# A change to a kernel

A Trainium2 kernel in raw Bass. Each change is traced through the code before it is run; then its result is given, and at the end why.

## The inputs

From the reference program:

~~~python
D_MODEL = 1024
BATCH = 1
SEQ = 256
DEPTH = 1
NSA_HEADS = 8
NSA_KV_GROUPS = 2
NSA_HEADS_PER_GROUP = NSA_HEADS // NSA_KV_GROUPS
NSA_HEAD_DIM = 64
CMP_BLOCK = 32
CMP_STRIDE = 16
CMP_RATIO = CMP_BLOCK // CMP_STRIDE
CMP_HIDDEN = 256
SLC_BLOCK = 64
SLC_TOPK = 16
WINDOW = 512
Q_BLOCK = 128
GLA_HEADS = 4
GLA_KEY_DIM = 64
GLA_VAL_DIM = 128
GLA_RANK = 16
GLA_TAU = 16.0
GLA_CHUNK = 64
MOE_GROUPS = 4
MOE_EXPERTS_PER_GROUP = 8
MOE_N_EXPERTS = MOE_GROUPS * MOE_EXPERTS_PER_GROUP
MOE_TOPK = 2
MOE_D_FF = 512
ROPE_THETA = 10000.0
EPS = 1e-6
NEG_INF = -1e30
FORCED_SCORE = 1e4
NSA_Q_W = NSA_HEADS * NSA_HEAD_DIM
NSA_KV_W = NSA_KV_GROUPS * NSA_HEAD_DIM
GLA_QK_W = GLA_HEADS * GLA_KEY_DIM
GLA_V_W = GLA_HEADS * GLA_VAL_DIM
IN_SPLITS = (NSA_Q_W,) + (NSA_KV_W,) * 6 + (3 * NSA_HEADS, GLA_QK_W, GLA_QK_W, GLA_V_W, GLA_RANK, GLA_V_W, D_MODEL, D_MODEL)
IN_WIDTH = sum(IN_SPLITS)
DEPTH_2 = 2
GRID_W = 64
CTX_LEN = 256
NORM_EPS = 1e-6
HEAD_DIM = 64
A_HEADS = 8
def setup_inputs(seed=0):
    out = dict(first_inputs(seed))
    for name, value in second_inputs(seed + 1).items():
        if name != "x":
            out[name + "_2"] = value
    return out
def setup_inputs(seed=0):
    import zlib
    import numpy as np
    out = dict(_drawn_inputs(seed))
    spreads = {}
    factors = {'cmp_pos_k': 8.0,
     'cmp_b1_k': 8.0,
     'cmp_b2_k': 8.0,
     'cmp_pos_v': 3.959,
     'cmp_b1_v': 8.0,
     'cmp_b2_v': 5.321,
     'gla_norm_g': 3.635,
     'b_grp': 3.368,
     'b_exp': 6.514,
     'g_final': 2.736,
     'ada_b_2': 7.038,
     'norm_g_2': 8.0,
     'a_sink_2': 8.0,
     'b_q_norm_g_2': 8.0,
     'b_w_uq_2': 4.258,
     'b_kv_norm_g_2': 8.0,
     'c_rpb_2': 8.0}
    for name, (base, spread) in spreads.items():
        noise = np.random.default_rng([zlib.crc32(name.encode()), seed]).standard_normal(out[name].shape)
        drawn = base * np.exp(spread * noise) if base else spread * noise
        out[name] = __import__('jax').numpy.asarray(drawn.astype(out[name].dtype))
    for name, factor in factors.items():
        out[name] = (out[name] * factor).astype(out[name].dtype)
    return out
~~~

## The kernel

This version passes the check below. Parts that the changes do not touch are left out, as marked.

~~~python
from collections import namedtuple
from contextlib import ExitStack
import numpy as np
import concourse.bass as bass
from concourse import mybir
from concourse.alu_op_type import AluOpType as ALU
F32 = mybir.dt.float32
F32R = mybir.dt.float32r
I32 = mybir.dt.int32
U32 = mybir.dt.uint32
ACT = mybir.ActivationFunctionType
X = mybir.AxisListType.X
# ... lines 13 to 41 left out
        self.ps, self.full, self.evac = ps, full, evac
        self.n = [0] * len(ps)
        self.named = {}
    def take(self, ring, name):
        b = ring.next()
        self.n[b] += 1
        t = Use(self.ps[b], self.full[b], self.evac[b], self.n[b])
        self.named.setdefault(name, []).append(t)
        return t
    def __getitem__(self, name):
        return self.named[name]
class Ring:
    def __init__(self, *banks):
        self.banks, self.at = banks, 0
    def next(self):
        b = self.banks[self.at % len(self.banks)]
        self.at += 1
        return b
# ... lines 60 to 62 left out
class Steps:
    def __init__(self, e, sem):
        self.e, self.sem, self.n = e, sem, 0
    def did(self, ins):
        ins.then_inc(self.sem, 1)
        self.n += 1
# ... lines 69 to 93 left out
class Weights:
# ... lines 95 to 98 left out
        self.tiles, self.order, self.last, self.ahead_of = {}, [], {}, {}
        self.done, self.ends = {}, {}
    def take(self, name):
        key, src, i = (self.side, name), self.source[name.split("/")[-1]], self.ring.next()
        self.n[i] += 16
        self.tiles[key] = Tile(shaped(self.views[i], src.shape), src, self.sems[i], self.n[i], i)
        self.order.append(key)
        self.ahead_of[key], self.last[i] = self.last.get(i), key
# ... lines 107 to 121 left out
def build(nc, d, out):
    with ExitStack() as ctx:
# ... lines 124 to 128 left out
        def sb(name, shape, dt=F32):
            return ctx.enter_context(nc.sbuf_tensor(name, shape, dt))
        ps = [ctx.enter_context(nc.psum_tensor(f"ps{i}", [128, 512], F32)) for i in range(8)]
        bank = Banks(ps, [sem(f"full{i}") for i in range(8)], [sem(f"evac{i}") for i in range(8)])
# ... lines 133 to 143 left out
        ss = sb("ss", [128, 8])
# ... lines 145 to 147 left out
        xs = sb("xs", [128, 2, 1024])
# ... lines 149 to 172 left out
        uA, uB = (m(n, [128, 8, 256], F32R) for n in ("uA", "uB"))
# ... lines 174 to 188 left out
        qT = m("qT", [128, 4, 256])
# ... lines 190 to 260 left out
        kr = Am[:, :, :, :].rearrange("p h b t -> p (h b t)")[:, 0:1024].rearrange("p (i n a r) -> p i n a r", i=2, n=4, a=2)
        grows = grow[:, :, :].rearrange("p i (m n) -> p i m n", m=2)
        xsm = xs[:, :, :].rearrange("p i (m n) -> p i m n", m=2)
        Q, E, go = la, tmp, q
        hsum = bT[:, 0, :]
        vcd = xs[0:120, 0, 0:512]
# ... lines 267 to 271 left out
        A_, V_, G_ = (Steps(None, sem(f"{n}_step")) for n in ("act", "dve", "pool"))
# ... lines 273 to 313 left out
        class Split:
            def __init__(self, tag, ab):
                self.names, self.on_pool, self.ab = [], [], ab
# ... lines 317 to 322 left out
            def add(self, name, on_pool=False):
                if name not in self.names:
                    self.names.append(name)
                    self.on_pool.append(on_pool)
                    W[name]
                return self.names.index(name)
# ... lines 329 to 338 left out
        S1, S2 = Split("s1", ab0), Split("s2", ab1)
        def act_splits(e, sp, name, more=0):
            upto = min(sp.names.index(name) + 1 + more, len(sp.names))
            for j in range(sp.at.get("act", 0), upto):
                w = W[sp.names[j]]
                if j >= NAB:
                    e.wait_ge(*sp.done[j - NAB])
                e.wait_ge(w.full, w.n)
                e.activation(sp.a(j), w.v, ACT.Copy).then_inc(sp.whole, 1)
            sp.at["act"] = max(upto, sp.at.get("act", 0))
        def rest_splits(e, who, sp, name, more=0):
            upto = min(sp.names.index(name) + 1 + more, len(sp.names))
            for j in range(sp.at.get(who, 0), upto):
                if sp.on_pool[j] == (who == "pool"):
                    w = W[sp.names[j]]
                    e.wait_ge(sp.whole, j + 1)
                    e.tensor_tensor(sp.b(j), w.v, sp.a(j).bitcast(F32), ALU.subtract).then_inc(sp.parts[j % NAB], 1)
                    W.release(sp.names[j], sp.parts[j % NAB], j // NAB + 1)
            sp.at[who] = max(upto, sp.at.get(who, 0))
        def three(e, out_, l, r, start, stop):
# ... lines 359 to 366 stand in the diff
                sp.ready(e, j)
                for i in tiles:
                    t, ts = use_[i], slice(i * 128, (i + 1) * 128)
                    if c == 0:
                        free(e, t)
                    for k in range(2):
                        x = 2 * c + k
                        ins = three(e, t.ps[:, 0:cols], (A[:, x, ts], B[:, x, ts]), (a[:, k, 0:cols], b[:, k, 0:cols]), x == 0, x == 7)
                    if c == 3:
                        ins.then_inc(t.full, 1)
                if c < 3:
# ... lines 378 to 383 stand in the diff
                j = sp.add(f"{name}.{c}", c in on_pool)
                a, b = sp.a(j), sp.b(j)
                sp.ready(e, j)
                for x in range(4):
                    t, cs = use_[x], slice(x * 128, (x + 1) * 128)
                    if c == 0:
                        free(e, t)
                    for k in range(2):
                        n = 2 * c + k
                        ins = three(e, t.ps[:, 0:256], (a[:, k, cs], b[:, k, cs]), (A[:, n, :], B[:, n, :]), n == 0, n == 7)
                    if c == 3:
                        ins.then_inc(t.full, 1)
                if c < 3:
                    sp.gone(j, ins)
                else:
                    sp.done[j] = (t.full, t.n)
# ... lines 400 to 403 left out
        def pe_to_T(e, name, cols, nk, ring_, *need):
            for s, v in need:
                e.wait_ge(s, v)
            for k0 in range(0, nk, 4):
                t = bank.take(ring_, name)
                free(e, t)
                for k in range(min(4, nk - k0)):
                    ins = e.transpose(t.ps[:, k * 128:k * 128 + 128], cols(k0 + k), ident)
                ins.then_inc(t.full, 1)
        def blocks(t, n=4):
            return t.ps[:, 0:n * 128].rearrange("p (k t) -> p k t", k=n)
# ... lines 415 to 419 left out
        def pe_norm(e, name, i, diag_, need, ring_):
            e.wait_ge(*need)
            rv = h[:, i, :].rearrange("p (d k) -> p k d", k=8)
            for k0 in (0, 4):
                t = bank.take(ring_, name)
# ... lines 425 to 428 left out
        def dve_norm(e, name, n, a, b2=None):
            for k0 in (0, 4):
# ... lines 431 to 436 left out
                e.tensor_tensor(x, blocks(t), bc(a[:, k0:k0 + 4], 2, 128), ALU.mult).then_inc(t.evac, 1)
# ... lines 438 to 440 left out
        def act_norm(e, name, n, i, A, shifted):
            for k0 in (0, 4):
# ... lines 443 to 448 left out
                e.activation(A[:, k0:k0 + 4, i * 128:(i + 1) * 128], bT[:, (c - 1) % 3, :].rearrange("p (k t) -> p k t", k=4),
                             ACT.Copy).then_inc(upper, 1)
# ... lines 451 to 465 left out
        def pool_rsqrt(e, c0, n, need):
# ... lines 467 to 469 left out
            e.tensor_tensor(rs[:, c0:c0 + n], ss[:, c0:c0 + n], nhalf[:, 0:n], ALU.pow).then_inc(rooted, 1)
# ... lines 471 to 554 left out
        def act_attend(e, at):
            for step in range(at.n + 4):
# ... lines 557 to 579 left out
                if 0 <= i < at.n:
# ... lines 581 to 585 left out
                    e.activation(at.T[:, i % 3, 0:nk], t.ps[:, 0:nk], ACT.Copy).then_inc(t.evac, 1)
# ... lines 587 to 638 left out
        def act_modulations(e):
            for l in range(2):
                for c in range(6):
# ... lines 642 to 644 left out
                    e.activation(rt[:, 2 * (c % 2):2 * (c % 2) + 2, :].rearrange("p a b -> p (a b)"), t.ps[:, :], ACT.Copy).then_inc(t.evac, 1)
# ... lines 646 to 673 left out
        def pool_decayed(e):
# ... lines 675 to 697 left out
            e.tensor_tensor(rs[:, :], ss[:, :], nhalf[:, 0:8], ALU.pow).then_inc(go_root, 1)
        def act_decayed(e):
            for l in range(len(STEPS)):
                yield
                e.wait_ge(far, l + 1)
                e.activation(E[:, :, :], E[:, :, :], ACT.Exp).then_inc(decay, 1)
# ... lines 704 to 749 left out
        def dve_decayed(e):
# ... lines 751 to 776 left out
            for i in range(2):
                t = bank["gla_o"][i]
                e.wait_ge(t.full, t.n)
# ... lines 780 to 788 stand in the diff
            for i in range(2):
                gov = go[:, i, :].rearrange("p (h e) -> p h e", h=4)
                V_.did(e.tensor_tensor(gov, gov, bc(rs[:, 4 * i:4 * i + 4], 2, 128), ALU.mult))
                V_.after()
                e.tensor_tensor(go[:, i, :], go[:, i, :], gr[:, i, :], ALU.mult).then_inc(go_done, 1)
        kT_zero = sem("kT_zero")
        def nsa_units():
            for kind in (1, 2):
                for i in range(2):
                    for hh in range(8):
                        g, n = hh // 4, 128 * (i + 1)
                        c = 256 + (kind - 1) * 128 + g * 64
                        yield {"nk": n, "q": qT[:, hh // 2, i * 128:(i + 1) * 128], "k": [(0, n, kT[:, hh % 2, 2 * (kind - 1) + g, 0:n])],
# ... lines 802 to 834 left out
        def near_units():
            for hh in range(16):
                for i in range(2):
                    yield {"nk": 512, "q": qcT[:, hh % 2, hh // 2, i * 128:(i + 1) * 128],
# ... lines 839 to 841 left out
                           "out": xs[:, i, hh * 64:hh * 64 + 64], "join": ALU.mult}
# ... lines 843 to 851 left out
        yn_zero, kcT_zero, ones_set = sem("yn_zero"), sem("kcT_zero"), sem("ones_set")
        abs_a, soft_a, roped, pos_used = sem("abs_a"), sem("soft_a"), sem("roped"), sem("pos_used")
# ... lines 854 to 860 stand in the diff
        def emptied(name, i=-1):
            t = bank[name][i]
            return t.evac, t.n
        def pe_first(e):
# ... lines 865 to 871 left out
            for i in range(2):
                t, ts = bank.take(ALL, "sm"), slice(i * 128, (i + 1) * 128)
                free(e, t)
                for k in range(8):
                    ins = three(e, t.ps[:, 0:40], (uA[:, k, ts], uB[:, k, ts]), (a[:, k, :], b[:, k, :]), k == 0, k == 7)
                ins.then_inc(t.full, 1)
            S1.done[j] = (t.full, t.n)
            pe_linT(e, S1, "gqk", uA, uB)
# ... lines 880 to 885 left out
            pe_lin(e, S1, "gv", uA, uB, 512, range(2))
            pe_lin(e, S1, "q", uA, uB, 512, range(2))
            pe_lin(e, S1, "kv", uA, uB, 512, range(2))
            pe_linT(e, S1, "kvc", uA, uB)
            pe_lin(e, S1, "gr", uA, uB, 512, range(2))
            t = bank.take(ALL, "la")
            free(e, t)
            e.wait_ge(*emptied("alow"))
            for j in range(2):
# ... lines 895 to 901 stand in the diff
                for j in range(16):
                    w = W[f"w1{'kv'[m]}.{j // 4}"]
# ... lines 904 to 909 left out
                    for c in range(4):
                        W.release(f"w1k.{c}", pos_used, 1)
# ... lines 912 to 921 stand in the diff
                for c in range(2):
                    o = (2 * m + c) * 30
# ... lines 924 to 947 stand in the diff
            e.wait_ge(kcT_zero, 2)
            for x in bank["qT"]:
# ... lines 950 to 972 stand in the diff
            e.wait_ge(go_done, 2)
            for i in range(2):
                pe_to_T(e, "ynT", lambda k: yn[:, i, :].rearrange("p (d k) -> p k d", k=4)[:, k, :], 4, ALL)
# ... lines 976 to 983 stand in the diff
                        free(e, t)
                        if i == 0 and c == 0:
# ... lines 986 to 996 left out
            for i in range(2):
                pe_to_T(e, "mxT", lambda k: grow[:, i, :].rearrange("p (d k) -> p k d", k=8)[:, k, :], 8, ALL)
            for x in bank["mxT"]:
                e.wait_ge(x.evac, x.n)
            for c in range(2):
                pe_lin(e, S1, f"out{c}", uA, uB, 512, range(2))
        def act_evac(e, name, outs, f=ACT.Copy):
            for t, o in zip(bank[name], outs):
                if o is not None:
                    e.wait_ge(t.full, t.n)
                    e.activation(o, t.ps[0:o.shape[0], 0:o.shape[1]], f).then_inc(t.evac, 1)
        def act_lin(e, sp, name, outs=(), f=ACT.Copy, more=3):
            act_splits(e, sp, f"{name}.3", more)
            act_evac(e, name, outs, f)
        def act_upper(e, name, i, A, n0):
            for k0 in (0, 4):
                t = bank[name][n0 + k0 // 4]
                e.wait_ge(t.full, t.n)
                e.activation(A[:, k0:k0 + 4, i * 128:(i + 1) * 128], blocks(t), ACT.Copy).then_inc(upper_out, 1)
        upper_out = sem("upper_out")
        n_upper = Count()
        def dve_lower(e, name, i, A, B, n0):
            for k0 in (0, 4):
# ... lines 1020 to 1022 left out
                e.tensor_tensor(B[o], blocks(t), A[o].bitcast(F32), ALU.subtract).then_inc(t.evac, 1)
        def act_first(e):
# ... lines 1025 to 1028 left out
            act_norm(e, "norm0", 0, 0, uA, False)
            act_splits(e, S1, "sm")
            act_norm(e, "norm0", 1, 1, uA, False)
# ... lines 1032 to 1034 left out
            act_splits(e, S1, "sm", 2)
            for i in range(2):
                t = bank["sm"][i]
                e.wait_ge(t.full, t.n)
                e.activation(gate[:, i, :], t.ps[:, 0:24], ACT.Sigmoid)
                e.activation(low[:, i, :], t.ps[:, 24:40], ACT.Copy).then_inc(t.evac, 1)
            act_lin(e, S1, "gqk", [])
            act_evac(e, "alow", [alow[:, :]])
            act_lin(e, S1, "gv", [gv[:, 0, :], None])
            act_lin(e, S1, "q", [q[:, i, :] for i in range(2)])
            act_lin(e, S1, "kv", [kv[:, i, :] for i in range(2)])
            act_lin(e, S1, "kvc", [])
            act_lin(e, S1, "gr", [gr[:, i, :] for i in range(2)], ACT.Silu)
            e.wait_ge(abs_a, 1)
            A_.did(e.activation(tmp[:, :, :], tmp[:, :, :], ACT.Exp, scale=-1.0))
            A_.after()
            e.wait_ge(ones_set, 1)
            e.activation(tmp[:, :, :], tmp[:, :, :], ACT.Ln, bias=ones[:, 0:1]).then_inc(soft_a, 1)
            act_lin(e, S1, "m00", [grows[:, i, 0, :] for i in range(2)], more=0)
            t = bank["hsum"][0]
# ... lines 1055 to 1066 stand in the diff
                for c in range(2):
# ... lines 1068 to 1074 stand in the diff
                e.activation(pc, pc, ACT.Exp, scale=0.125).then_inc(c_exp, 1)
            for i in range(2):
# ... lines 1077 to 1085 stand in the diff
            e.wait_ge(t.full, t.n)
# ... lines 1087 to 1094 stand in the diff
                act_upper(e, "mxT", i, uA, 2 * i)
            act_lin(e, S1, "out0")
            act_lin(e, S1, "out1")
        def dve_lin(e, sp, name, outs=(), more=3):
            rest_splits(e, "dve", sp, f"{name}.3", more)
            for t, o in zip(bank[name], outs):
                if o is not None:
                    e.wait_ge(t.full, t.n)
                    e.tensor_copy(o, t.ps[:, 0:o.shape[1]]).then_inc(t.evac, 1)
        def rope_half(e, dst1, dst2, x1, x2, co, si, tmps, done=None):
            a, b, c, f = tmps
            V_.after()
# ... lines 1107 to 1109 left out
            V_.did(e.tensor_tensor(f, x1, si, ALU.mult))
            V_.after()
            e.tensor_tensor(dst1, a, b, ALU.subtract)
            ins = e.tensor_tensor(dst2, c, f, ALU.add)
            if done is None:
                V_.did(ins)
            else:
                ins.then_inc(done, 1)
        def own_half(e, dst, which, i, name, n=4):
            t = bank[name][i]
            e.wait_ge(t.full, t.n)
            for hp in range(2):
                o = slice(64 * hp, 64 * hp + 64)
                ins = e.tensor_copy(dst[o, hp, which, i * 128:(i + 1) * 128], blocks(t, n)[o])
            ins.then_inc(t.evac, 1)
        def chain(ins):
            V_.did(ins)
            V_.after()
        def dve_first(e):
# ... lines 1129 to 1151 left out
            rest_splits(e, "dve", S1, "sm", 2)
            dve_lin(e, S1, "gqk")
# ... lines 1154 to 1156 left out
            dve_lin(e, S1, "gv", [None, gv[:, 1, :]])
            dve_lin(e, S1, "q")
            dve_lin(e, S1, "kv")
            dve_lin(e, S1, "kvc")
# ... lines 1161 to 1172 left out
            dve_lin(e, S1, "gr")
# ... lines 1174 to 1179 left out
            e.scalar_tensor_tensor(out=tmp[:, :, :], in0=la[:, :, :], scalar=-1.0, in1=la[:, :, :], op0=ALU.mult, op1=ALU.max).then_inc(abs_a, 1)
            e.wait_ge(soft_a, 1)
            chain(e.scalar_tensor_tensor(out=la[:, :, :], in0=la[:, :, :], scalar=0.0, in1=tmp[:, :, :], op0=ALU.min, op1=ALU.subtract))
# ... lines 1183 to 1188 stand in the diff
                e.wait_ge(*emptied("kv", i))
                rope_half(e, qv[:, :, 0, :], qv[:, :, 1, :], qv[:, :, 0, :], qv[:, :, 1, :], bc(cos[:, i, :], 1, 8), bc(sin[:, i, :], 1, 8),
                          [rt[:, n, :].rearrange("p (h r) -> p h r", h=8) for n in range(4)])
                kw = kv[:, i, 0:256].rearrange("p (h a r) -> p h a r", h=4, a=2)
                ko = kr[:, i, :, 0, :].rearrange("p h (a r) -> p h a r", a=2)
                rope_half(e, ko[:, :, 0, :], ko[:, :, 1, :], kw[:, :, 0, :], kw[:, :, 1, :], bc(cos[:, i, :], 1, 4), bc(sin[:, i, :], 1, 4),
# ... lines 1195 to 1201 stand in the diff
                    t = bank["qT"][i]
                    e.wait_ge(t.full, t.n)
                    e.tensor_copy(qT[:, :, i * 128:(i + 1) * 128], blocks(t)).then_inc(t.evac, 1)
                own_half(e, kT, slice(0, 4), i, "krT")
            t = bank["w2"][0]
# ... lines 1207 to 1213 left out
            V_.after()
            e.tensor_copy(kcr[0:15, :, 1, :], kcr[0:15, :, 0, :]).then_inc(kcr_ready, 1)
            t = bank["kcrT"][0]
# ... lines 1217 to 1222 left out
            ins.then_inc(t.evac, 1)
            t = bank["w2"][1]
# ... lines 1225 to 1231 stand in the diff
                            bc(C("bd")[0:120, :].rearrange("p (g h) -> p g h", g=2), 3, 64), ALU.mult).then_inc(t.evac, 1)
            pc = [rt[:, i, 0:120].rearrange("p (h n) -> p h n", h=8) for i in range(2)]
            for i in range(2):
                t = bank["cmp_s"][i]
# ... lines 1236 to 1239 left out
                chain(e.tensor_reduce(st[:, i, :], pc[i], X, ALU.max))
                e.tensor_tensor(pc[i], pc[i], bc(st[:, i, :], 2, 15), ALU.subtract).then_inc(c_top, 1)
            for i in range(2):
                e.wait_ge(c_exp, i + 1)
                e.tensor_reduce(st[:, 2 + i, :], pc[i], X, ALU.add).then_inc(c_sum, 1)
                e.wait_ge(c_sum, i + 1)
                chain(e.tensor_tensor(pc[i], pc[i], bc(C("cmpok")[:, 15 * i:15 * i + 15], 1, 8), ALU.mult))
# ... lines 1247 to 1252 stand in the diff
            beside(dve_attend(e, NSA, V_), rest)
            for i in range(2):
                if i == 1:
                    t = bank["ynT"][i]
                    e.wait_ge(t.full, t.n)
                    e.tensor_copy(ynT[:, :, i * 128:(i + 1) * 128], blocks(t)).then_inc(t.evac, 1)
# ... lines 1259 to 1268 stand in the diff
                    t, g = bank[f"pnsa{c}"][i], bank[f"pgla{c}"][i]
                    if c == 0:
                        e.wait_ge(gates, i + 1)
                    else:
                        e.wait_ge(*emptied("m11", i))
# ... lines 1274 to 1284 left out
            for i in range(2):
                dve_lower(e, "mxT", i, uA, uB, 2 * i)
            for c in range(2):
                dve_lin(e, S1, f"out{c}")
# ... lines 1289 to 1292 left out
        def pool_first(e):
# ... lines 1294 to 1296 left out
            pool_norm(e, 0, uA, uB)
            rest_splits(e, "pool", S1, "sm")
            pool_norm(e, 1, uA, uB)
# ... lines 1300 to 1308 left out
            for hp in range(2):
                if hp == 1:
# ... lines 1311 to 1322 stand in the diff
                G_.after()
                if i == 0:
# ... lines 1325 to 1353 left out
        def act_rows(e, name, dst, n=0):
            for t, o in zip(bank[name][n:n + 2], row_places(dst)):
                e.wait_ge(t.full, t.n)
                e.activation(o, blocks(t), ACT.Copy).then_inc(t.evac, 1)
        def pe_plain_lin(e, name, cols):
            use_ = [bank.take(FOUR, "ctx/" + name) for _ in range(2)]
            for c in range(4):
                w = W[f"ctx/{name}.{c}"]
                e.wait_ge(w.full, w.n)
                for i, t in enumerate(use_):
                    if c == 0:
                        free(e, t)
                    for k in range(2):
                        ins = e.matmul(t.ps[:, 0:cols], Uc[:, 2 * c + k, i * 128:(i + 1) * 128], w.v[:, k, 0:cols], start=c + k == 0, stop=c + k == 4)
# ... lines 1368 to 1374 left out
        def pe_plain_linT(e, name):
            use_ = [bank.take(FOUR, "ctx/" + name) for _ in range(4)]
# ... lines 1377 to 1502 left out
        def act_context_a(e):
# ... lines 1504 to 1508 left out
            for i, t in enumerate(bank["ctx/kva"]):
# ... lines 1510 to 1512 left out
                e.activation(ckc[:, i, :], t.ps[:, 256:512], ACT.Copy).then_inc(t.evac, 1)
            yield
        def act_context(e):
# ... lines 1516 to 1542 left out
            for i in range(2):
                t = bank["cqaT"][i]
                e.wait_ge(t.full, t.n)
                e.activation(qaTc[:, :, i * 128:(i + 1) * 128], blocks(t), ACT.Copy).then_inc(t.evac, 1)
                yield
                yield
            for c in range(2):
                yield from quiet(2)
                for x in range(2):
                    t = bank["cqh"][2 * c + x]
                    e.wait_ge(t.full, t.n)
                    e.activation(qbTc[0:96, 4 * c + 2 * x:4 * c + 2 * x + 2, :], t.ps[0:96, :].rearrange("p (h t) -> p h t", h=2), ACT.Copy).then_inc(t.evac, 1)
                    yield
            for c in range(2):
                yield from quiet(2)
                for x in range(2):
                    t = bank["ckh"][2 * c + x]
                    e.wait_ge(t.full, t.n)
                    e.activation(kbTc[0:96, 4 * c + 2 * x:4 * c + 2 * x + 2, :], t.ps[0:96, :].rearrange("p (h t) -> p h t", h=2), ACT.Copy).then_inc(t.evac, 1)
# ... lines 1562 to 1564 left out
            for i in range(2):
                t = bank["cmT"][2 * i]
                e.wait_ge(t.full, t.n)
                e.activation(Uc[:, 0:4, i * 128:(i + 1) * 128], blocks(t), ACT.Copy).then_inc(t.evac, 1)
# ... lines 1569 to 1583 left out
            for c in (2, 3):
                yield from quiet(3)
                for x in (0, 2):
                    t = bank[f"ctx/c{c}"][x]
                    e.wait_ge(t.full, t.n)
                    e.activation(kcTc[:, 4 * (c - 2) + x, :], t.ps[:, 0:256], ACT.Copy).then_inc(t.evac, 1)
# ... lines 1590 to 1597 left out
        def dve_context(e):
# ... lines 1599 to 1601 left out
            for i in range(2):
# ... lines 1603 to 1614 left out
                e.tensor_tensor(cqTc[:, :, i * 128:(i + 1) * 128], blocks(t, 3), bc(S("qng"), 2, 128), ALU.mult).then_inc(t.evac, 1)
                t = bank["cckT"][i]
                e.wait_ge(t.full, t.n)
                e.tensor_tensor(ckTc[:, :, i * 128:(i + 1) * 128], blocks(t, 2), bc(S("kvng"), 2, 128), ALU.mult).then_inc(t.evac, 1)
# ... lines 1619 to 1648 left out
            for i in range(2):
                t = bank["cmT"][2 * i + 1]
                e.wait_ge(t.full, t.n)
                e.tensor_copy(Uc[:, 4:8, i * 128:(i + 1) * 128], blocks(t)).then_inc(t.evac, 1)
# ... lines 1653 to 1711 left out
        class Pace:
# ... lines 1713 to 1715 left out
            def go(self):
# ... lines 1717 to 1725 left out
        A = bT[:, 2, 328:392].rearrange("p (i n) -> p i n", i=2)
# ... lines 1727 to 1740 left out
        def pe_route(e, steps):
# ... lines 1742 to 1757 left out
            mm(e, t.ps[:, 64:96], [(C("ones"), A[:, 0, :]), (C("ones"), A[:, 1, :])]).then_inc(t.full, 1)
# ... lines 1759 to 1761 left out
        def act_route(e, steps):
# ... lines 1763 to 1768 left out
            for i in range(2):
                e.activation(turned_rows(i), h[:, i, :].rearrange("p (d k) -> p k d", k=8), ACT.Copy, scale=rs[:, i:i + 1]).then_inc(scaled_h, 1)
# ... lines 1771 to 1777 left out
        def dve_route(e, steps):
# ... lines 1779 to 1835 left out
            e.tensor_reduce(cnt[:, :], t.ps[:, 64:96], X, ALU.max).then_inc(t.evac, 1)
# ... lines 1837 to 1843 left out
        def pe_sparse(e, steps):
# ... lines 1845 to 1895 left out
            def down(p):
                x = sbank["turn"][p]
                e.wait_ge(x.evac, x.n)
                use_ = [sbank.take(MOE, "y") for _ in range(2)]
# ... lines 1900 to 1940 left out
        def act_sparse(e, steps):
            pace = Pace(steps, CTX_STEPS - CTX_BEFORE, CTX_POINTS)
            for p in range(GROUPS):
# ... lines 1944 to 1958 left out
                e.activation(hT[:, p % 2, :], t.ps[:, :], ACT.Copy).then_inc(t.evac, 1)
                for _ in range(4):
                    pace.go()
                for c in range(2):
# ... lines 1963 to 1967 left out
                    e.activation(yk[:, p % 2, c * 512:c * 512 + 512], t.ps[:, :], ACT.Copy).then_inc(t.evac, 1)
# ... lines 1969 to 2090 left out
        def act_dense(e, steps):
# ... lines 2092 to 2094 left out
            e.activation(combT, t.ps[0:32, 0:256], ACT.Copy).then_inc(t.evac, 1)
            for x in range(32):
# ... lines 2097 to 2100 left out
                e.activation(cb[:, x % 2, :], t.ps[:, 0:256], ACT.Copy).then_inc(t.evac, 1)
# ... lines 2102 to 2248 left out
        def act_res_squares(e, n0):
            for i in range(2):
# ... lines 2251 to 2253 left out
                e.activation(xs[:, 0, :], h[:, i, :], ACT.Square, scale=1.0 / 32.0, accum_out=ss[:, i:i + 1]).then_inc(res_sq, 1)
        def act_second(e):
# ... lines 2256 to 2270 left out
            e.activation(qaT[:, :, 0:128], blocks(t), ACT.Copy).then_inc(t.evac, 1)
# ... lines 2272 to 2322 left out
        def dve_mean_squares(e, cols, n, c0):
            for i in range(2):
                chain(e.tensor_tensor_reduce(xs[:, 0, 0:n], cols(i), cols(i), 1.0, 0.0, ALU.mult, ALU.add, ss[:, c0 + i:c0 + i + 1]))
            e.tensor_scalar(ss[:, c0:c0 + 2], ss[:, c0:c0 + 2], 1.0 / n, EPS, ALU.mult, ALU.add).then_inc(low_sum2, 1)
        def dve_second(e):
            e.wait_ge(moe_done, 1)
            for t, o in zip(bank["grown"], row_places(grown)):
                e.wait_ge(t.full, t.n)
                e.tensor_copy(o, blocks(t)).then_inc(t.evac, 1)
# ... lines 2332 to 2370 left out
            for i in range(2):
# ... lines 2372 to 2377 left out
                if i == 1:
                    t = bank["qaT"][i]
                    e.wait_ge(t.full, t.n)
                    e.tensor_copy(qaT[:, :, i * 128:(i + 1) * 128], blocks(t)).then_inc(t.evac, 1)
                own_half(e, kaTx, slice(0, 2), i, "kaT", 2)
            for i in range(2):
                t = bank["cqT"][i]
                e.wait_ge(t.full, t.n)
                e.tensor_tensor(cqT[:, :, i * 128:(i + 1) * 128], blocks(t, 3), bc(S("qng"), 2, 128), ALU.mult).then_inc(t.evac, 1)
                t = bank["ckT"][i]
                e.wait_ge(t.full, t.n)
                e.tensor_tensor(ckT[:, :, i * 128:(i + 1) * 128], blocks(t, 2), bc(S("kvng"), 2, 128), ALU.mult).then_inc(t.evac, 1)
# ... lines 2390 to 2440 left out
            beside(dve_attend(e, NEAR, V_, lambda i: e.wait_ge(bias_set, i // 4 + 1)), work)
# ... lines 2442 to 2450 left out
        def pool_second(e):
# ... lines 2452 to 2458 left out
            for c0 in (0, 4):
                e.wait_ge(low_sum2, c0 // 4 + 1)
                e.tensor_tensor(rs[:, c0:c0 + 2], ss[:, c0:c0 + 2], nhalf[:, 0:2], ALU.pow).then_inc(low_root2, 1)
# ... lines 2462 to 2514 left out
        def sp_second(e):
# ... lines 2516 to 2518 left out
            e.dma_start(out.rearrange("o (t p) d -> p (o t) d", p=128), xs[:, :, :]).then_inc(s_out, 16)
# ... lines 2520 to 2557 left out
        def _(e):
# ... lines 2559 to 2566 left out
            W.ring, W.sems, W.n, W.last = Ring(*range(8)), [sem(f"v{i}") for i in range(8)], [0] * 8, {}
# ... lines 2568 to 2570 left out
        def _(e):
# ... lines 2572 to 2577 left out
        def _(e):
# ... lines 2579 to 2584 left out
        def _(e):
# ... lines 2586 to 2591 left out
        def _(e):
# ... lines 2593 to 2639 left out
def tiles(w, k, *cols):
# ... lines 2641 to 2724 left out
~~~

## The check

Each version is built for the chip and then run in the instruction-level simulator with its race detector on. The run must end, and the outputs must be finite and agree with the reference within bounds. A version can fail by a data race, a semaphore race, a deadlock, NaN or inf, wrong values, a read of memory that it has not written, or a refusal by the build. The simulator fills memory that was never written with NaN and refuses most reads of bytes that still belong to an earlier tile.

## Change 1, to the kernel above

~~~diff
--- before.py
+++ after.py
@@ -359,8 +359,8 @@
             for n, (x, y) in enumerate(((0, 0), (0, 1), (1, 0))):
                 ins = e.matmul(out_, l[x], r[y], start=start and n == 0, stop=stop and n == 2)
             return ins
-        def pe_lin(e, sp, name, A, B, cols, tiles, on_pool=()):
-            use_ = {i: bank.take(ALL, name) for i in tiles}
+        def pe_lin_steps(e, sp, name, A, B, cols, tiles, on_pool=(), ring_=None):
+            use_ = {i: bank.take(ring_ or ALL, name) for i in tiles}
             for c in range(4):
                 j = sp.add(f"{name}.{c}", c in on_pool)
                 a, b = sp.a(j), sp.b(j)
@@ -378,6 +378,10 @@
                     sp.gone(j, ins)
                 else:
                     sp.done[j] = (t.full, t.n)
+                yield
+        def pe_lin(*args):
+            for _ in pe_lin_steps(*args):
+                pass
         def pe_linT(e, sp, name, A, B, on_pool=()):
             use_ = [bank.take(ALL, name) for _ in range(4)]
             for c in range(4):
@@ -780,9 +784,9 @@
                 e.tensor_copy(go[:, i, :], t.ps[:, :]).then_inc(t.evac, 1)
                 e.wait_ge(t.evac, t.n)
                 V_.after()
-                V_.did(e.tensor_tensor(xs[:, 0, 0:512], go[:, i, :], go[:, i, :], ALU.mult))
+                V_.did(e.tensor_tensor(E[:, :, :].rearrange("p a b -> p (a b)"), go[:, i, :], go[:, i, :], ALU.mult))
                 V_.after()
-                V_.did(e.tensor_reduce(ss[:, 4 * i:4 * i + 4], xs[:, 0, 0:512].rearrange("p (h e) -> p h e", h=4), X, ALU.add))
+                V_.did(e.tensor_reduce(ss[:, 4 * i:4 * i + 4], E[:, :, :].rearrange("p a b -> p (a b)").rearrange("p (h e) -> p h e", h=4), X, ALU.add))
             V_.after()
             e.tensor_scalar(ss[:, :], ss[:, :], 1.0 / 128, EPS, ALU.mult, ALU.add).then_inc(go_sum, 1)
             e.wait_ge(go_root, 1)
@@ -854,7 +858,7 @@
         kcr_ready = sem("kcr_ready")
         c_top, c_exp, c_sum, c_rec, c_norm = (sem(f"cmp_{n}") for n in ("top", "exp", "sum", "rec", "norm"))
         gates, mix_done = sem("gates"), sem("mix_done")
-        ALL, FIVE, ONE, TWO, FOUR, MOE = Ring(*range(8)), Ring(0, 1, 2, 3, 4), Ring(5), Ring(6, 7), Ring(0, 1, 2, 3), Ring(4, 5, 6, 7)
+        ALL, SIX, FIVE, ONE, TWO, FOUR, MOE = Ring(*range(8)), Ring(0, 1, 2, 3, 4, 5), Ring(0, 1, 2, 3, 4), Ring(5), Ring(6, 7), Ring(0, 1, 2, 3), Ring(4, 5, 6, 7)
         def use(name, i=-1):
             t = bank[name][i]
             return t.full, t.n
@@ -895,7 +899,8 @@
                 ins = e.matmul(t.ps[:, j * 256:(j + 1) * 256], S("wa2")[0:16, j * 128:(j + 1) * 128], alow[:, :], start=True, stop=True)
             ins.then_inc(t.full, 1)
             pe_lin(e, S1, "m00", uA, uB, 512, range(2))
-            t = bank.take(ALL, "hsum")
+            m10 = pe_lin_steps(e, S1, "m10", uA, uB, 512, range(2), range(4), TWO)
+            t = bank.take(SIX, "hsum")
             free(e, t)
             e.wait_ge(*emptied("kvc"))
             for m in range(2):
@@ -912,10 +917,12 @@
             ins.then_inc(t.full, 1)
             for c in range(4):
                 W.release(f"w1v.{c}", t.full, t.n)
-            for i in range(2):
-                pe_to_T(e, "qT", lambda k: q[:, i, k * 128:(k + 1) * 128], 4, ALL, (roped, 2))
-                pe_to_T(e, "krT", lambda k: kr[:, i, k, :, :].rearrange("p a r -> p (a r)"), 4, ALL)
-            t = bank.take(ALL, "fold")
+            next(m10)
+            next(m10)
+            for i in range(2):
+                pe_to_T(e, "qT", lambda k: q[:, i, k * 128:(k + 1) * 128], 4, SIX, (roped, 2))
+                pe_to_T(e, "krT", lambda k: kr[:, i, k, :, :].rearrange("p a r -> p (a r)"), 4, SIX)
+            t = bank.take(SIX, "fold")
             free(e, t)
             e.wait_ge(*emptied("hsum"))
             for m in range(2):
@@ -924,24 +931,23 @@
                     ins = e.matmul(t.ps[:, o:o + 30], hsum[:, m * 256 + c * 128:m * 256 + (c + 1) * 128], C("fold"), start=True, stop=True)
             ins.then_inc(t.full, 1)
             for m in range(2):
+                next(m10)
                 w2 = S("w2k" if m == 0 else "w2v").rearrange("p (c n) -> p c n", c=2)
-                t = bank.take(ALL, "w2")
+                t = bank.take(SIX, "w2")
                 free(e, t)
                 e.wait_ge(*emptied("fold"))
                 for g in range(2):
                     ins = mm(e, t.ps[0:15, g * 64:g * 64 + 64], [(hid[:, m, c, 15 * g:15 * g + 15], w2[:, c, :]) for c in range(2)])
                 ins.then_inc(t.full, 1)
                 if m == 0:
-                    t = bank.take(ALL, "kcrT")
+                    t = bank.take(SIX, "kcrT")
                     free(e, t)
                     e.wait_ge(kcr_ready, 1)
                     for g in range(2):
                         ins = e.transpose(t.ps[:, g * 16:g * 16 + 15], kcr[0:15, g, :, :].rearrange("p a r -> p (a r)"), ident[0:15, 0:15])
                     ins.then_inc(t.full, 1)
-            pe_lin(e, S1, "m10", uA, uB, 512, range(2), range(4))
-            for c in range(3):
-                S1.add(f"m01.{c}", True)
-            t = bank.take(ALL, "vcd")
+            m01 = pe_lin_steps(e, S1, "m01", uA, uB, 512, range(2), range(3), TWO)
+            t = bank.take(SIX, "vcd")
             free(e, t)
             e.wait_ge(*emptied("w2"))
             e.matmul(t.ps[0:120, 0:128], C("sel")[0:15, :], vc[0:15, :, :].rearrange("p g d -> p (g d)"), start=True, stop=True).then_inc(t.full, 1)
@@ -950,23 +956,26 @@
                 e.wait_ge(x.evac, x.n)
             e.wait_ge(*emptied("kcrT"))
             for i in range(2):
-                t = bank.take(ALL, "cmp_s")
+                t = bank.take(SIX, "cmp_s")
                 free(e, t)
                 for hh in range(8):
                     ins = e.matmul(t.ps[:, hh * 15:hh * 15 + 15], qT[:, hh // 2, i * 128:(i + 1) * 128], kcT[:, hh % 2, hh // 4, 0:15],
                                    start=True, stop=True)
                 ins.then_inc(t.full, 1)
-            for i in range(2):
-                t = bank.take(ALL, "cmp_t")
+            next(m01)
+            for i in range(2):
+                next(m01)
+                t = bank.take(SIX, "cmp_t")
                 free(e, t)
                 e.wait_ge(c_norm, i + 1)
                 e.transpose(t.ps[0:120, 0:128], rt[:, i, 0:120], ident).then_inc(t.full, 1)
                 e.wait_ge(t.evac, t.n)
-                t = bank.take(ALL, "cmp_o")
+                t = bank.take(SIX, "cmp_o")
                 free(e, t)
                 if i == 0:
                     e.wait_ge(*emptied("vcd"))
                 e.matmul(t.ps[:, :], rt[0:120, 2 + i, 0:128], vcd, start=True, stop=True).then_inc(t.full, 1)
+            next(m01)
             rest = turns(pe_modulations(e, ONE), pe_decayed(e, TWO))
             beside(pe_attend(e, NSA, FIVE, [(kT_zero, 2)] + [emptied("krT", i) for i in range(2)]), rest)
             e.wait_ge(*emptied("nsa_o"))
@@ -976,8 +985,7 @@
                 pe_to_T(e, "ogT", lambda k: go[:, i, :].rearrange("p (d k) -> p k d", k=4)[:, k, :], 4, ALL)
             for c in range(2):
                 if c == 1:
-                    for m in range(2):
-                        pe_lin(e, S1, f"m{m}1", uA, uB, 512, range(2))
+                    pe_lin(e, S1, "m11", uA, uB, 512, range(2))
                 for n, x, p in (("ynT", ynT, "pnsa"), ("ogT", ogT, "pgla")):
                     for i in range(2):
                         ts, t = slice(i * 128, (i + 1) * 128), bank.take(ALL, p + str(c))
@@ -1055,12 +1063,11 @@
             e.wait_ge(lower, 4)
             e.wait_ge(t.full, t.n)
             e.activation(hsum, t.ps[:, :], ACT.Copy).then_inc(t.evac, 1)
-            act_splits(e, S1, "m10.2")
-            for i in range(2):
-                t = bank["qT"][i]
-                if i == 0:
-                    e.wait_ge(t.full, t.n)
-                    e.activation(qT[:, :, i * 128:(i + 1) * 128], blocks(t), ACT.Copy).then_inc(t.evac, 1)
+            act_splits(e, S1, "m10.3")
+            t = bank["qT"][0]
+            e.wait_ge(t.full, t.n)
+            e.activation(qT[:, :, 0:128], blocks(t), ACT.Copy).then_inc(t.evac, 1)
+            act_splits(e, S1, "m01.0")
             t = bank["fold"][0]
             e.wait_ge(t.full, t.n)
             for m in range(2):
@@ -1068,7 +1075,8 @@
                     o = (2 * m + c) * 30
                     ins = e.activation(hid[:, m, c, :], t.ps[:, o:o + 30], ACT.Gelu_apprx_tanh, bias=S("b1k" if m == 0 else "b1v")[:, c:c + 1])
             ins.then_inc(t.evac, 1)
-            act_lin(e, S1, "m10", [grows[:, i, 1, :] for i in range(2)])
+            act_splits(e, S1, "m01.2")
+            act_evac(e, "m10", [grows[:, i, 1, :] for i in range(2)])
             for i in range(2):
                 e.wait_ge(c_top, i + 1)
                 pc = rt[:, i, 0:120].rearrange("p (h n) -> p h n", h=8)
@@ -1077,9 +1085,12 @@
                 t = bank["cmp_t"][i]
                 e.wait_ge(t.full, t.n)
                 e.activation(rt[0:120, 2 + i, 0:128], t.ps[0:120, 0:128], ACT.Copy).then_inc(t.evac, 1)
+                if i == 0:
+                    act_splits(e, S1, "m01.3")
                 t = bank["cmp_o"][i]
                 e.wait_ge(t.full, t.n)
                 e.activation(yn[:, i, :], t.ps[:, :], ACT.Copy).then_inc(t.evac, 1)
+            act_lin(e, S1, "m01", [xsm[:, i, 0, :] for i in range(2)], more=0)
             rest = turns(act_modulations(e), act_decayed(e))
             beside(act_attend(e, NSA), rest)
             t = bank["ynT"][0]
@@ -1087,8 +1098,9 @@
             e.activation(ynT[:, :, 0:128], blocks(t), ACT.Copy).then_inc(t.evac, 1)
             for i in range(2):
                 e.activation(grow[:, i, :], grow[:, i, :], ACT.Sigmoid).then_inc(gates, 1)
-            for m in range(2):
-                act_lin(e, S1, f"m{m}1", [xsm[:, i, m, :] for i in range(2)], ACT.Sigmoid)
+            for i in range(2):
+                e.activation(xsm[:, i, 0, :], xsm[:, i, 0, :], ACT.Sigmoid).then_inc(gates, 1)
+            act_lin(e, S1, "m11", [xsm[:, i, 1, :] for i in range(2)], ACT.Sigmoid)
             e.wait_ge(load1, 48)
             act_squares(e, [h[:, 2, :], h[:, 3, :]], 2, bT[:, 0:2, :].rearrange("p a n -> p (a n)"))
             for i in range(2):
@@ -1183,6 +1195,7 @@
             chain(e.tensor_scalar(la[:, :, :], la[:, :, :], 1.0 / 16.0, None, ALU.mult))
             for j in range(2):
                 e.tensor_tensor_scan(cum[:, j, :], ones[:, :], la[:, j, :], 0.0, ALU.mult, ALU.add).then_inc(cum_ready, 1)
+            dve_lin(e, S1, "m00", more=0)
             for i in range(2):
                 qv = q[:, i, :].rearrange("p (h a r) -> p h a r", h=8, a=2)
                 e.wait_ge(*emptied("q", i))
@@ -1195,7 +1208,6 @@
                           [rt[:, n, 0:128].rearrange("p (h r) -> p h r", h=4) for n in range(4)])
                 V_.after()
                 e.tensor_copy(kr[:, i, :, 1, :], kr[:, i, :, 0, :]).then_inc(roped, 1)
-            dve_lin(e, S1, "m00")
             e.wait_ge(kT_zero, 2)
             for i in range(2):
                 if i == 1:
@@ -1225,7 +1237,6 @@
             e.wait_ge(t.full, t.n)
             e.tensor_tensor(vc[0:15, :, :], t.ps[0:15, 0:128].rearrange("p (g n) -> p g n", g=2), bc(S("b2v")[0:15, :], 1, 2),
                             ALU.add).then_inc(t.evac, 1)
-            dve_lin(e, S1, "m10")
             t = bank["vcd"][0]
             e.wait_ge(t.full, t.n)
             e.tensor_tensor(vcd.rearrange("p (g h d) -> p g h d", g=2, h=4), bc(t.ps[0:120, 0:128].rearrange("p (g d) -> p g d", g=2), 2, 4),
@@ -1247,6 +1258,7 @@
             for i in range(2):
                 e.wait_ge(c_rec, i + 1)
                 e.tensor_tensor(pc[i], pc[i], bc(st[:, 2 + i, :], 2, 15), ALU.mult).then_inc(c_norm, 1)
+            dve_lin(e, S1, "m01", more=0)
             for i in range(2):
                 e.wait_ge(*emptied("cmp_o", i))
             rest = turns(dve_modulations(e), dve_decayed(e))
@@ -1259,10 +1271,11 @@
                 t = bank["ogT"][i]
                 e.wait_ge(t.full, t.n)
                 e.tensor_tensor(ogT[:, :, i * 128:(i + 1) * 128], blocks(t), bc(S("glang"), 2, 128), ALU.mult).then_inc(t.evac, 1)
+            rest_splits(e, "dve", S1, "m11.2")
             for c in range(2):
                 sm = grows if c == 0 else xsm
                 if c == 1:
-                    dve_lin(e, S1, "m01")
+                    e.wait_ge(gates, 4)
                     dve_lin(e, S1, "m11")
                 for i in range(2):
                     o = grow[:, i, c * 512:c * 512 + 512]
@@ -1311,12 +1324,13 @@
                     e.wait_ge(kT_zero, 1)
                 e.memset(kT[64 - 64 * hp:128 - 64 * hp, hp, :, :], 0.0).then_inc(kT_zero, 1)
             e.wait_ge(kT_zero, 2)
-            rest_splits(e, "pool", S1, "m01.2")
+            rest_splits(e, "pool", S1, "m01.1")
             e.wait_ge(*use("krT"))
             e.memset(Am[:, :, :, :], 0.0)
             e.wait_ge(cum_ready, 2)
             e.memset(Q[:, :, :], 0.0)
             e.memset(K[:, :, :], 0.0).then_inc(qk_zero, 1)
+            rest_splits(e, "pool", S1, "m01.2")
             for i in range(2):
                 e.wait_ge(c_sum, i + 1)
                 G_.did(e.tensor_tensor(st[:, 2 + i, :], st[:, 2 + i, :], C("minus").to_broadcast([128, 8]), ALU.pow))
~~~

### Trace

1. Hunks in order.
- `pe_lin` becomes the generator `pe_lin_steps` with a ring argument, plus a draining wrapper.
- `dve_decayed` squares into `E` (tmp) instead of `xs[:, 0, 0:512]`.
- Ring `SIX` (banks 0-5) is added.
- PE: m10 is stepped on `TWO` (banks 6, 7) among hsum, qT, fold and w2; m01 among vcd, cmp_s, cmp_t and cmp_o. These compression tiles move to `SIX`, and only m11 stays in the last loop.
- ACT: splits are regrouped, m01 is evacuated raw into `xsm[:, i, 0, :]`, and two in-place sigmoids raise `gates` to 4.
- DVE: m00.3 is split before rope, m10's call goes, m01.3 is split after `c_norm`, `m11.2` is split early, and `gates` 4 is awaited.
- Pool: m01.2 is split after `qk_zero`.

2. Generator counts. m10 is advanced by two `next` calls before qT, then once for each m: four, so chunks 0 to 3 all run. m01 gets one after cmp_s, two in the cmp_t loop and one after it: also four. The fourth call does its work before its `yield`, so `t.full` is incremented. Names enter S1 as m10.0-3, m01.0-3, then m11, because the body runs only on `next`. Printed `pe_lin` calls are positional; callers in left-out lines cannot be checked.

3. PSUM slots. `SIX` starts at zero: hsum 0; qT0 1, krT0 2, qT1 3, krT1 4; fold 5; w2k 0, kcrT 1, w2v 2, vcd 3; cmp_s 4, 5; cmp_t0 0, cmp_o0 1, cmp_t1 2, cmp_o1 3. Could one `free` wait on something later? kcrT waits for qT0, copied by ACT before fold; w2v for krT0, copied by DVE before w2; cmp_s1 for fold, evacuated by ACT's Gelu; cmp_o1 for vcd, which DVE evacuates before the softmax. Each emptier comes earlier in its own queue. Per-bank counts in `take` are shared across rings, so mixing `ALL`, `SIX` and `TWO` keeps the values right.

4. Banks 6 and 7. m10 stays open there while transposes and matmuls write banks 0-5. The Trainium skill says a `first_mm` matmul clears written-bits over its own bank and quadrants only, so the partial sums survive. m01 then takes 6 and 7, and its first chunk waits for m10's evacuations. ACT performs them after `act_splits(e, S1, "m01.2")`. Does that split wait on m01 itself? It waits `sp.done[j - NAB]`. NAB is defined in left-out lines, but the old `act_lin` for m10 also split through m01.2 before evacuating, while m01's matmuls came after attention; that constrains NAB to at least 3. With 3, m01.2 waits only for m10.3, which PE issues before w2v. No circle.

5. ACT against PE at the front, taking NAB 3. `act_splits(e, S1, "m10.3")` waits for m10.0 done; PE issues it right after hsum, before qT, and Pool supplies its lower part. Next comes the qT0 copy, then m01.0, which waits for m10.1, also before qT. Fold's Gelu follows; PE's fold matmul waits on hsum's evacuation. m01.1 waits for m10.2, issued after fold and before the first w2, so it does not need the Gelu. m10.3 follows `kcr_ready`, set by DVE from w2k after Gelu, which ACT has already issued. The chain closes.

6. Pool and DVE tails. Pool splits through m01.1, then waits krT and `cum_ready`, both earlier events, clears Q and K, and splits m01.2. PE needs m01.2 at the cmp_t loop's second trip. Pool's `c_sum` work comes next; ACT's exps feed it after evacuating m10. Does PE's first m01 chunk block `c_norm`? cmp_s is already issued, so softmax proceeds independently. DVE reaches m01.3 after both `c_norm` increments; ACT splits m01.3 after cmp_t0, waiting for m01.0 done, already issued. PE's last chunk then has both halves. DVE's index skips the Pool entries m10.0-3 and m01.0-2, since those carry `on_pool` true.

7. Split semaphores. With three slots, m01.0 is incremented by Pool and m01.3 by DVE on the same `parts` entry. ACT raises `whole` for m01.3 only after PE finished m01.0, which waited for Pool's part. The two increments are ordered.

8. m00.3 before rope: DVE has passed `soft_a`, and ACT's m00.3 split follows that activation directly. PE's m00 precedes its `roped` wait. With `more=0`, only Pool-owned entries are omitted.

9. The raw m01 evacuation writes `xs[:, i, 0:512]`, where `vcd = xs[0:120, 0, 0:512]` lives. PE reads vcd in both cmp_o matmuls. ACT evacuates m01 after waiting for cmp_o1's `full`; the skill says matmuls complete in program order, so both reads are over. The old scratch in the same bytes would have destroyed m01, and that hunk redirects it to `E`. Other uses of xs during attention, modulations included, would be in left-out lines.

10. Scratch in E. `la` and `tmp` have 2 x 256 columns, so the flattened view has the needed 512. DVE waits for `gla_o[i]` full before the square. Could a later decay step still read E for i = 1? ACT's exps are consumed by the decay steps feeding the scores, ahead of outputs; lines 751-776 are left out, so this is not fully visible. Between trips, the reduce is counted by `V_.did` and the next square follows `V_.after()`.

11. The in-place sigmoid reads xsm, written earlier by ACT itself. The order comes through others: `pe_decayed` takes banks 6 and 7 after m01's evacuations, and ACT waits for ynT0 `full` from PE after `go_done`. DVE's `gates` 4 covers four increments from one in-order queue; c = 0 still uses values 1 and 2.

12. m11 tail. DVE's early `m11.2` needs ACT splits waiting on m01.1 to m01.3, all done before attention. ACT's m11.3 waits for PE m11.0, after the c = 0 projections. DVE handles c = 0 after m11.2, then splits m11.3. `ALL` takes eight consecutive banks for ynT, ogT, pnsa0 and pgla0; m11 reuses ynT's, already evacuated. pgla1 reuses pnsa0's, emptied by the c = 0 combine.

13. No fault emerges in the printed lines. The riskiest new access is m01's early result in xs over vcd and through attention: the wait on cmp_o1's `full` closes the first part and the moved scratch the second. What remains is unseen users of xs and E. The forecast is a pass.

Verdict before the run: it passes the check (chance of passing: 79 in 100).

### Result

The version passed the check. It also gave the right result on a Trainium2 chip.

## Why change 1 passed

A near version deadlocked:

~~~text
DeadlockException: Deadlock detected!
simulate(): machine quiescent with 19 timeline(s) still parked — deadlock:
  core 0 I-10617: parked on SemWait { wait: SyncWait { sync_type: semaphore, id: 104, ant_name: Some("full4"), wait_mode: sem_ge_imm, wait_value: Some(4), wait_reg: None }, receive_overhead_ns: 4 }
  core 0 I-13030: parked on SemWait { wait: SyncWait { sync_type: semaphore, id: 103, ant_name: Some("full3"), wait_mode: sem_ge_imm, wait_value: Some(5), wait_reg: None }, receive_overhead_ns: 7 }
[cut]
~~~

From that version to this one (the hunks that bear on the fault; 6 others are left out):

~~~diff
--- before.py
+++ after.py
@@ -360,6 +360,6 @@
                 ins = e.matmul(out_, l[x], r[y], start=start and n == 0, stop=stop and n == 2)
             return ins
-        def pe_lin_steps(e, sp, name, A, B, cols, tiles, on_pool=()):
-            use_ = {i: bank.take(ALL, name) for i in tiles}
+        def pe_lin_steps(e, sp, name, A, B, cols, tiles, on_pool=(), ring_=None):
+            use_ = {i: bank.take(ring_ or ALL, name) for i in tiles}
             for c in range(4):
                 j = sp.add(f"{name}.{c}", c in on_pool)
@@ -859,5 +859,5 @@
         c_top, c_exp, c_sum, c_rec, c_norm = (sem(f"cmp_{n}") for n in ("top", "exp", "sum", "rec", "norm"))
         gates, mix_done = sem("gates"), sem("mix_done")
-        ALL, FIVE, ONE, TWO, FOUR, MOE = Ring(*range(8)), Ring(0, 1, 2, 3, 4), Ring(5), Ring(6, 7), Ring(0, 1, 2, 3), Ring(4, 5, 6, 7)
+        ALL, SIX, FIVE, ONE, TWO, FOUR, MOE = Ring(*range(8)), Ring(0, 1, 2, 3, 4, 5), Ring(0, 1, 2, 3, 4), Ring(5), Ring(6, 7), Ring(0, 1, 2, 3), Ring(4, 5, 6, 7)
         def use(name, i=-1):
             t = bank[name][i]
@@ -900,6 +900,6 @@
             ins.then_inc(t.full, 1)
             pe_lin(e, S1, "m00", uA, uB, 512, range(2))
-            m10 = pe_lin_steps(e, S1, "m10", uA, uB, 512, range(2), range(4))
-            t = bank.take(ALL, "hsum")
+            m10 = pe_lin_steps(e, S1, "m10", uA, uB, 512, range(2), range(4), TWO)
+            t = bank.take(SIX, "hsum")
             free(e, t)
             e.wait_ge(*emptied("kvc"))
@@ -921,7 +921,7 @@
             next(m10)
             for i in range(2):
-                pe_to_T(e, "qT", lambda k: q[:, i, k * 128:(k + 1) * 128], 4, ALL, (roped, 2))
-                pe_to_T(e, "krT", lambda k: kr[:, i, k, :, :].rearrange("p a r -> p (a r)"), 4, ALL)
-            t = bank.take(ALL, "fold")
+                pe_to_T(e, "qT", lambda k: q[:, i, k * 128:(k + 1) * 128], 4, SIX, (roped, 2))
+                pe_to_T(e, "krT", lambda k: kr[:, i, k, :, :].rearrange("p a r -> p (a r)"), 4, SIX)
+            t = bank.take(SIX, "fold")
             free(e, t)
             e.wait_ge(*emptied("hsum"))
@@ -934,5 +934,5 @@
                 next(m10)
                 w2 = S("w2k" if m == 0 else "w2v").rearrange("p (c n) -> p c n", c=2)
-                t = bank.take(ALL, "w2")
+                t = bank.take(SIX, "w2")
                 free(e, t)
                 e.wait_ge(*emptied("fold"))
@@ -941,5 +941,5 @@
                 ins.then_inc(t.full, 1)
                 if m == 0:
-                    t = bank.take(ALL, "kcrT")
+                    t = bank.take(SIX, "kcrT")
                     free(e, t)
                     e.wait_ge(kcr_ready, 1)
~~~

The easiest place to break is an m10 accumulation held open while other tiles are taken. `m10` takes two banks at its first `next(m10)` and its tiles reach `full` only at the fourth chunk. Any tile that rotates onto those banks earlier makes `free(e, t)` wait for an evacuation of m10 that needs matmuls PE has yet to issue. The passing code prevents this with `range(4), TWO)` for m10 (banks 6 and 7) and `SIX` for hsum through kcrT.

In the near version all came from `ALL`. After hsum, the takes are m10 (two), qT and krT (four), fold, w2, kcrT: kcrT is eight after m10's first tile, so it gets that tile's bank. It is taken after the third `next(m10)` and before the fourth, so PE blocks itself.

The message fits: `full3` at 5 is one use above m10's first tile and is likely the wait for kcrT; `full4` at 4 is likely m10's second tile, which `sp.done` gives for m10.3 and the split of m01.2 would need. If norm0 takes four banks and alow one, both from `ALL` (lines left out), hsum is take 26 counted from 0, and m10 lands on banks 3 and 4, use 4 each.

The rule is inferred from `take` and the calls of `free`, whose body is left out: a bank's next use waits for the evacuation of its last.

The trace in hindsight. The forecast was right. Steps 3 and 4 decided it: the `SIX` slots recount correctly, and m10 on banks 6 and 7 meets no other tile before m01, whose first chunk comes after the fourth `next(m10)`. The trace asked whether a `free` waits on something later, but did not ask what a shared ring would do to the open tile, and step 13 named vcd and xs as riskiest.

One detail of step 12 is false. The `ynT` and `ogT` calls of `pe_to_T` stand in one `for i in range(2)` loop, so the takes run ynT0, ogT0, ynT1, ogT1, and m11 reuses the banks of ynT0 and ogT0, not both of ynT's. The conclusion stands, because DVE empties ogT0 before its early `m11.2` split. The other steps hold as far as the printed lines show.

Step 5 took NAB as 3, which is left out; the parked `full4` wait at 4 likely supports it. Steps 9 and 10 left unseen users of xs and E, step 11 the body of `pe_decayed`, and step 12 the combine that empties pnsa0. The simulator pass settles these doubts for the simulator, and the chip run gave the right result.

To carry over. When a multi-chunk PSUM accumulation is interleaved with other tiles on one rotating bank ring, count the takes between its first and last chunk: if the count wraps onto its bank, the `free` waits on matmuls later in the same PE queue.
